# A change to a kernel

A Trainium2 kernel in Tile for eight cores. Each change is traced through the code before it is run; then its result is given, and at the end why.

## The inputs

From the reference program:

~~~python
D_MODEL = 2048
BATCH = 1
SEQ = 256
DEPTH = 1
N_MIXERS = 3
N_HEADS = 16
HEAD_DIM = D_MODEL // N_HEADS
D_FF = 4 * D_MODEL
CONV_WIDTH = 31
MOBA_BLOCK = 256
MOBA_TOPK = 3
MOBA_Q_CHUNK = 16
FOX_Q_BLOCK = 128
NORM_EPS = 1e-6
NEG_INF = -1e30
LAYER_MIXERS = tuple(i % N_MIXERS for i in range(DEPTH))
N_CONV = LAYER_MIXERS.count(0)
N_MOBA = LAYER_MIXERS.count(1)
N_FOX = LAYER_MIXERS.count(2)
kernel_name = 'hybrid_conv_moba_fox_decoder'
_drawn_inputs = setup_float32
def setup_float32(seed: int = 0) -> dict:
    key = jax.random.key(0)
    ks = iter(jax.random.split(key, 32))
    d = D_MODEL
    sd = d ** -0.5
    return {
        'x': _normal(next(ks), (BATCH, SEQ, d), 1.0),
        'c': _normal(next(ks), (BATCH, d), 1.0),
        'norm1_g': 1.0 + _normal(next(ks), (DEPTH, d), 0.02),
        'norm2_g': 1.0 + _normal(next(ks), (DEPTH, d), 0.02),
        'mod_w': _normal(next(ks), (DEPTH, d, 6 * d), 0.5 * sd),
        'mod_b': _normal(next(ks), (DEPTH, 6 * d), 0.02),
        'mlp_w1': _normal(next(ks), (DEPTH, d, D_FF), sd),
        'mlp_w2': _normal(next(ks), (DEPTH, D_FF, d), D_FF ** -0.5),
        'conv_w_in': _normal(next(ks), (N_CONV, d, 2 * d), sd),
        'conv_b_in': _normal(next(ks), (N_CONV, 2 * d), 0.02),
        'conv_dw_w': _normal(next(ks), (N_CONV, CONV_WIDTH, d), CONV_WIDTH ** -0.5),
        'conv_dw_b': _normal(next(ks), (N_CONV, d), 0.02),
        'conv_ln_g': 1.0 + _normal(next(ks), (N_CONV, d), 0.02),
        'conv_ln_b': _normal(next(ks), (N_CONV, d), 0.02),
        'conv_w_out': _normal(next(ks), (N_CONV, d, d), sd),
        'conv_b_out': _normal(next(ks), (N_CONV, d), 0.02),
        'moba_w_qkv': _normal(next(ks), (N_MOBA, d, 3 * d), sd),
        'moba_q_g': 1.0 + _normal(next(ks), (N_MOBA, HEAD_DIM), 0.02),
        'moba_k_g': 1.0 + _normal(next(ks), (N_MOBA, HEAD_DIM), 0.02),
        'moba_w_o': _normal(next(ks), (N_MOBA, d, d), sd),
        'fox_w_in': _normal(next(ks), (N_FOX, d, 4 * d + N_HEADS), sd),
        'fox_b_f': 2.0 + _normal(next(ks), (N_FOX, N_HEADS), 0.5),
        'fox_q_g': 1.0 + _normal(next(ks), (N_FOX, HEAD_DIM), 0.02),
        'fox_k_g': 1.0 + _normal(next(ks), (N_FOX, HEAD_DIM), 0.02),
        'fox_w_o': _normal(next(ks), (N_FOX, d, d), sd),
    }
def setup_float32(seed=0):
    import zlib
    import numpy as np
    out = dict(_drawn_inputs(seed))
    spreads = {}
    factors = {'norm1_g': 4.607,
     'norm2_g': 3.335,
     'conv_b_in': 4.783,
     'conv_ln_g': 4.246,
     'conv_ln_b': 4.767,
     'conv_b_out': 2.942,
     'conv_dw_b': 7.004}
    for name, (base, spread) in spreads.items():
        noise = np.random.default_rng([zlib.crc32(name.encode()), seed]).standard_normal(out[name].shape)
        drawn = base * np.exp(spread * noise) if base else spread * noise
        out[name] = jnp.asarray(drawn.astype(out[name].dtype))
    for name, factor in factors.items():
        out[name] = (out[name] * factor).astype(out[name].dtype)
    return out
def setup_inputs():
    return {k: jnp.asarray(v).astype(jnp.bfloat16) for k, v in setup_float32(0).items()}
~~~

## The kernel

This version passes the check below.

~~~python
from concourse import mybir
import concourse.bass as bass
from concourse.masks import make_identity
BF = mybir.dt.bfloat16
F32 = mybir.dt.float32
AF = mybir.ActivationFunctionType
OP = mybir.AluOpType
AX = mybir.AxisListType
GROUPS = [list(range(8))]
ALL = ("core_a", "core_b", "hbm")
TAPS = 31
EPS = 1e-6
R_DW, R_MODB, R_BIN, R_N1, R_N2, R_DWB, R_LNG, R_LNB, R_BOUT, NROWS = 0, 31, 37, 39, 40, 41, 42, 43, 44, 45
def input_shard_spec():
    return {
        "x": (None, None, ALL),
        "norm1_g": (None, ALL),
        "norm2_g": (None, ALL),
        "conv_dw_w": (None, None, ALL),
        "conv_dw_b": (None, ALL),
        "conv_ln_g": (None, ALL),
        "conv_ln_b": (None, ALL),
        "conv_b_out": (None, ALL),
        "conv_w_out": (None, None, ALL),
        "mlp_w1": (None, None, ALL),
        "mlp_w2": (None, ALL, None),
    }
def sync_dep(tc, frm, to, reason):
    tc.add_manual_dep(
        frm.ins, to.ins.name,
        mybir.DependencyInfo(mybir.DependencyClass.Sync, mybir.DependencyReason.DATA),
        reason=reason,
    )
def kernel(tc, ins, outs):
    ET = mybir.EngineType
    with (
        tc.sbuf_pool(name="wts", bufs=1) as wp,
        tc.sbuf_pool(name="act", bufs=1) as ap,
        tc.sbuf_pool(name="tmp", bufs=2) as tp,
        tc.psum_pool(name="acc", bufs=6) as accp,
        tc.psum_pool(name="misc", bufs=2) as mp,
        tc.manual_schedule(engines={ET.PE, ET.Activation, ET.DVE, ET.Pool, ET.SP}),
    ):
        build(tc, ins, outs[0], wp, ap, tp, accp, mp)
def build(tc, ins, out, wp, ap, tp, accp, mp):
    nc = tc.nc
    V, A, T, P, S = nc.vector, nc.scalar, nc.tensor, nc.gpsimd, nc.sync
    if True:
        def acc(name):
            return accp.tile([128, 512], F32, tag="acc", name=name)
        def misc(name, dt=F32, cols=512):
            return mp.tile([128, cols], dt, tag="misc", name=name)
        def small(name, n=2):
            return ap.tile([128, n], F32, name=name)
        x_own = ap.tile([128, 2, 256], BF, name="x_own")
        c_row = ap.tile([16, 128], BF, name="c_row")
        crow = ap.tile([40, 256], BF, name="crow")
        crow2 = ap.tile([5, 256], BF, name="crow2")
        S.dma_start(out=x_own[:], in_=ins["x"][0].rearrange("(b p) d -> p b d", p=128))
        A.dma_start(out=c_row[:], in_=ins["c"][0].rearrange("(k p) -> k p", p=128))
        pid = S.partition_id()
        dummy = small("dummy", 1)
        V.memset(dummy[:], 0.0)
        A.activation(dummy[:], dummy[:], AF.Silu)
        ident = ap.tile([128, 128], BF, name="ident")
        make_identity(nc, ident[:])
        cpad = ap.tile([128, 16, 32], BF, name="cpad")
        V.memset(cpad[:], 0.0)
        ones_c = ap.tile([128, 1], BF, name="ones_c")
        V.memset(ones_c[:], 1.0 / 2048)
        ones_f = small("ones_f", 1)
        V.memset(ones_f[:], 1.0)
        u_pad = ap.tile([128, 2, 288], BF, name="u_pad")
        V.memset(u_pad[:, :, 0:32], 0.0)
        hs = ap.tile([128, 2, 258], BF, name="hs")
        V.memset(hs[:, :, 257:258], 0.0)
        shpad = ap.tile([128, 16, 32], BF, name="shpad")
        V.memset(shpad[:], 0.0)
        identf = ap.tile([128, 128], F32, name="identf")
        V.tensor_copy(identf[:], ident[:])
        id32 = ap.tile([128, 32], BF, name="id32")
        with nc.allow_low_precision("a 0/1 pattern"):
            V.tensor_reduce(id32[:], ident[:].rearrange("p (j c) -> p c j", j=4), AX.X, OP.add)
        modSC = wp.tile([128, 16, 256], BF, tag="ma", name="modSC")
        modSH = wp.tile([128, 16, 256], BF, tag="mb", name="modSH")
        w_in = wp.tile([128, 16, 2, 256], BF, tag="w16", name="w_in")
        w_out = wp.tile([128, 16, 256], BF, name="w_out")
        modG1 = wp.tile([128, 16, 256], BF, name="modG1")
        w1 = wp.tile([128, 16, 1024], BF, name="w1")
        mw = ins["mod_w"][0].rearrange("(k p) n -> p k n", p=128)
        loads = []
        LIMIT = 3 * 512 * 1024
        def load(dst, src, gate=None):
            d = S.dma_start(out=dst, in_=src)
            n = 2
            for e in dst.shape:
                n *= e
            tot = n
            for dd, m in reversed(loads):
                tot += m
                if tot > LIMIT:
                    sync_dep(tc, d, dd, "throttle")
                    break
            if gate is not None:
                sync_dep(tc, d, gate, "exchange first")
            loads.append((d, n))
            return d
        def load_mod(dst, chunk, gate=None):
            for q in range(2):
                load(dst[:, 8 * q:8 * q + 8, :], mw[:, 8 * q:8 * q + 8, bass.ds(pid * 256 + 2048 * chunk, 256)],
                     gate if q == 0 else None)
        wi = ins["conv_w_in"][0].rearrange("(k p) (h n) -> p k h n", p=128, h=2)
        def load_win(k0, k1, gate=None):
            for h in range(2):
                load(w_in[:, k0:k1, h, :], wi[:, k0:k1, h, bass.ds(pid * 256, 256)], gate)
                gate = None
        wo = ins["conv_w_out"][0].rearrange("(k p) n -> p k n", p=128)
        w1r = ins["mlp_w1"][0].rearrange("(k p) n -> p k n", p=128)
        w1v = w1r.rearrange("p (r i) n -> p i r n", i=2)
        w1t = w1.rearrange("p (r i) n -> p i r n", i=2)
        w2r = ins["mlp_w2"][0].rearrange("(k p) n -> p k n", p=128)
        S.dma_start(out=crow[R_MODB:R_MODB + 6, :],
                    in_=ins["mod_b"][0].rearrange("(j d) -> j d", j=6)[:, bass.ds(pid * 256, 256)])
        S.dma_start(out=crow[R_N1:R_N1 + 1, :], in_=ins["norm1_g"][:, :])
        load_mod(modSC, 1)
        S.dma_start(out=crow[R_DW:R_DW + 31, :], in_=ins["conv_dw_w"][0])
        S.dma_start(out=crow[R_BIN:R_BIN + 2, :],
                    in_=ins["conv_b_in"][0].rearrange("(j d) -> j d", j=2)[:, bass.ds(pid * 256, 256)])
        ex = ap.tile([128, 4096], BF, name="ex")
        xT_all = ex.rearrange("p (r j t) -> p r j t", r=8, j=2)
        v_all = ex.rearrange("p (j r t) -> p j r t", r=8, j=2)
        o_all = ex.rearrange("p (q r t) -> p q r t", r=8, q=2)
        sx_all = ap.tile([128, 8, 2], F32, name="sx_all")
        m_all = ap.tile([128, 8, 2], F32, name="m_all")
        sh_all = ap.tile([128, 8, 2], F32, name="sh_all")
        ln_all = ap.tile([128, 8, 4], F32, name="ln_all")
        h_all = ap.tile([128, 2, 8, 258], BF, name="h_all")
        s2_all = ap.tile([128, 8, 2], F32, name="s2_all")
        recv = ap.tile([128, 2, 8, 256], BF, name="recv")
        with tc.collective(
            replica_groups=GROUPS, sems=18,
            shared_outs=[ex[:], sx_all[:], m_all[:], sh_all[:], ln_all[:], h_all[:], s2_all[:], recv[:]],
        ) as cc:
            sems = list(cc.sems)
            def gather(dst, src, pattern="R p f -> S p R f"):
                sem = sems.pop(0)
                n = cc.remote_dma_broadcast_einops(dst, src, remote_sem=sem, repeat=pattern)
                cc.wait_inc(sem, n, acquire=[dst])
            def mv_part(ps, w, n, lhs, ks):
                for k in ks:
                    g = k % 4
                    T.matmul(ps[32 * g:32 * g + 32, 0:n], lhsT=lhs[:, k, :], rhs=w[:, k, 0:n],
                             start=(k < 4), stop=(k >= 12), tile_position=(0, 32 * g))
            def mv_rows(ps, n, name):
                rows = tp.tile([128, 512], F32, tag="mrows", name="mr_" + name)
                A.copy(rows[:, 0:n], ps[:, 0:n])
                return rows
            def mv_cols(rows, n, name):
                cp = misc("mc_" + name)
                for b in range(n // 128):
                    T.matmul(cp[:, b:b + 1], lhsT=rows[:, 128 * b:128 * b + 128], rhs=ones_f[:], start=True, stop=True)
                return cp
            def modvec(w, name):
                ps = misc("mv_" + name)
                mv_part(ps, w, 256, cpad, range(16))
                return mv_cols(mv_rows(ps, 256, name), 256, name)
            def row_bcast(ps, col0, col):
                T.transpose(ps[:, col0:col0 + 128], col.to_broadcast([128, 128]), identf[:])
            def rstd_cols(dst, mean_sq, name):
                t = small("rt_" + name)
                V.tensor_scalar(t[:], mean_sq, EPS, None, OP.add)
                A.activation(t[:], t[:], AF.Sqrt)
                V.reciprocal(dst, t[:])
            xT = ap.tile([128, 2, 256], BF, name="xT")
            xps = misc("xps", BF, 1024)
            for j in range(2):
                for b in range(2):
                    T.transpose(xps[:, 256 * j + 128 * b:256 * j + 128 * b + 128],
                                x_own[:, b, 128 * j:128 * j + 128], ident[:])
            cps = misc("cps", BF, 1024)
            T.transpose(cps[:, 0:16], c_row[:], ident[0:16, 0:16])
            A.activation(cpad[:, :, 0], cps[:, 0:16], AF.Silu)
            xT_copy = V.tensor_copy(xT[:], xps[:, 0:512].rearrange("p (j t) -> p j t", j=2))
            gather(xT_all[:].rearrange("p r j t -> p r (j t)"), xT[:].rearrange("p j t -> p (j t)"))
            sx = small("sx")
            junk = ap.tile([128, 256], F32, name="junk")
            for b in range(2):
                A.activation(junk[:], x_own[:, b, :], AF.Square, scale=2048 ** -0.5, accum_out=sx[:, b:b + 1])
            gather(sx_all[:], sx[:])
            A.activation(dummy[:], dummy[:], AF.Sqrt)
            load_win(0, 2, xT_copy)
            ccol = ap.tile([128, 2, NROWS], F32, name="ccol")
            def con(row, j=None):
                return ccol[:, :, row] if j is None else ccol[:, j, row:row + 1]
            kps = misc("kps", BF, 1024)
            for j in range(2):
                T.transpose(kps[:, 64 * j:64 * j + 40], crow[:, 128 * j:128 * j + 128], ident[0:40, 0:40])
            V.tensor_copy(ccol[:, :, 0:40], kps[:, 0:128].rearrange("p (j n) -> p j n", j=2)[:, :, 0:40])
            mA = modvec(modSC, "sc1")
            mcol = small("mcol")
            m1 = small("m1")
            V.tensor_scalar(m1[:], con(R_MODB + 1), 1.0, None, OP.add)
            V.tensor_tensor(mcol[:], mA[:, 0:2], m1[:], OP.add)
            m_op = V.tensor_tensor(mcol[:], mcol[:], con(R_N1), OP.mult)
            gather(m_all[:], mcol[:])
            load_win(2, 5, m_op)
            load_win(5, 8)
            load_mod(modSH, 0)
            load_win(8, 12)
            load_win(12, 16)
            for r, n in ((R_N2, "norm2_g"), (R_DWB, "conv_dw_b"),
                         (R_LNG, "conv_ln_g"), (R_LNB, "conv_ln_b"), (R_BOUT, "conv_b_out")):
                S.dma_start(out=crow2[r - 40:r - 39, :], in_=ins[n][:, :])
            diag = ap.tile([128, 2, TAPS, 32], BF, name="diag")
            for j in range(2):
                P.tensor_tensor(diag[:, j], id32[:].unsqueeze(1).to_broadcast([128, TAPS, 32]),
                                ccol[:, j, R_DW:R_DW + TAPS].unsqueeze(2).to_broadcast([128, TAPS, 32]), OP.mult)
            sxt = small("sxt")
            V.tensor_reduce(sxt[:], sx_all[:].rearrange("p r b -> p b r"), AX.X, OP.add)
            r1 = small("r1")
            rstd_cols(r1[:], sxt[:], "x")
            A.activation(dummy[:], dummy[:], AF.Sigmoid)
            rps = misc("rps")
            for b in range(2):
                row_bcast(rps, 128 * b, r1[:, b:b + 1])
            rstd1 = ap.tile([128, 256], F32, name="rstd1")
            V.tensor_copy(rstd1[:], rps[:, 0:256])
            xg = ap.tile([128, 8, 2, 256], BF, name="xg")
            for r in range(8):
                for j in range(2):
                    V.scalar_tensor_tensor(xg[:, r, j, :], xT_all[:, r, j, :], m_all[:, r, j:j + 1], rstd1[:],
                                           OP.mult, OP.mult)
            u_ps = {}
            for j in range(2):
                for h in range(2):
                    u_ps[h, j] = acc(f"u{h}{j}")
            def s1(j, h, k):
                T.matmul(u_ps[h, j][:, 0:256], lhsT=w_in[:, k, h, 128 * j:128 * j + 128],
                         rhs=xg[:, k // 2, k % 2, :], start=(k == 0), stop=(k == 15))
            def s1_k(ks):
                for k in ks:
                    for j in range(2):
                        for h in range(2):
                            s1(j, h, k)
            s1_k(range(8))
            mS = modvec(modSH, "sh1")
            shcol = small("shcol")
            V.tensor_tensor(shcol[:], mS[:, 0:2], con(R_MODB + 0), OP.add)
            gather(sh_all[:], shcol[:])
            V.tensor_copy(shpad[:, :, 0], sh_all[:].rearrange("p r j -> p (r j)"))
            s1_k(range(8, 12))
            kps2 = misc("kps2", BF, 1024)
            for j in range(2):
                T.transpose(kps2[:, 8 * j:8 * j + 5], crow2[:, 128 * j:128 * j + 128], ident[0:5, 0:5])
            V.tensor_copy(ccol[:, :, 40:45], kps2[:, 0:16].rearrange("p (j n) -> p j n", j=2)[:, :, 0:5])
            win_f = w_in[:].rearrange("p k h n -> p k (h n)")
            bps = misc("bps")
            mv_part(bps, win_f, 512, shpad, range(12))
            for k in range(12, 16):
                for h in (1, 0):
                    s1(0, h, k)
            mv_part(bps, win_f, 512, shpad, range(12, 16))
            brow = mv_rows(bps, 512, "b")
            for k in range(12, 16):
                for h in (1, 0):
                    s1(1, h, k)
            bcs = mv_cols(brow, 512, "b")
            bcol = small("bcol", 4)
            V.tensor_tensor(bcol[:].rearrange("p (h j) -> p j h", h=2),
                            bcs[:, 0:4].rearrange("p (h j) -> p j h", h=2), ccol[:, :, R_BIN:R_BIN + 2], OP.add)
            for q in range(2):
                load(w_out[:, 8 * q:8 * q + 8, :], wo[:, 8 * q:8 * q + 8, :])
            load_mod(modG1, 2)
            modB = [wp.tile([128, 16, 256], BF, tag=("ma", "mb")[q], name=f"modB{q}") for q in range(2)]
            sg = [ap.tile([128, 256], F32, name=f"sg{j}") for j in range(2)]
            for j in range(2):
                A.activation(sg[j][:], u_ps[1, j][:, 0:256], AF.Sigmoid, bias=bcol[:, 2 + j:3 + j])
            A.activation(dummy[:], dummy[:], AF.Sqrt)
            pts, cvs = [], []
            for j in range(2):
                glu_op = V.scalar_tensor_tensor(u_pad[:, j, 30:286], u_ps[0, j][:, 0:256], bcol[:, j:j + 1], sg[j][:],
                                                OP.add, OP.mult)
                cps = [acc(f"cp{j}{q}") for q in range(4)]
                for s in range(8):
                    for i in range(4):
                        for g in range(4):
                            k = 4 * s + g
                            if k < TAPS:
                                T.matmul(cps[i][32 * g:32 * g + 32, 0:256], lhsT=diag[32 * i:32 * i + 32, j, k, :],
                                         rhs=u_pad[32 * i:32 * i + 32, j, k:k + 256],
                                         start=(s == 0), stop=(k + 4 >= TAPS), tile_position=(32 * i, 32 * g))
                pt = ap.tile([128, 1024], BF, name=f"pt{j}")
                pts.append((pt, cps))
            load_mod(modB[0], 4, glu_op)
            vf = ap.tile([128, 2, 256], F32, name="vf")
            st_ps = misc("st_ps")
            first = True
            for j in range(2):
                pt, cps = pts[j]
                for i in range(4):
                    (A.copy if i % 2 == 0 else V.tensor_copy)(pt[:, 256 * i:256 * i + 256], cps[i][:, 0:256])
                cv = misc(f"cv{j}")
                for i in range(4):
                    T.matmul(cv[32 * i:32 * i + 32, 0:256], lhsT=id32[:], rhs=pt[:, 256 * i:256 * i + 256],
                             start=True, stop=True, tile_position=(0, 32 * i))
                v16 = tp.tile([128, 256], BF, tag="v16", name="v16")
                q16 = tp.tile([128, 256], BF, tag="q16", name="q16")
                V.tensor_scalar(v16[:], cv[:, 0:256], con(R_DWB, j), None, OP.add)
                q_op = A.activation(q16[:], cv[:, 0:256], AF.Square, bias=con(R_DWB, j))
                A.activation(vf[:, j, :], cv[:, 0:256], AF.Identity, bias=con(R_DWB, j))
                for s, src in enumerate((v16, q16)):
                    for b in range(2):
                        cidx = 4 * j + 2 * s + b
                        T.matmul(st_ps[:, cidx:cidx + 1], lhsT=src[:, 128 * b:128 * b + 128], rhs=ones_c[:],
                                 start=True, stop=True)
            st = small("st", 4)
            V.tensor_copy(st[:], st_ps[:, 0:4])
            V.tensor_tensor(st[:], st[:], st_ps[:, 4:8], OP.add)
            gather(ln_all[:], st[:])
            lt = small("lt", 4)
            V.tensor_reduce(lt[:], ln_all[:].rearrange("p r b -> p b r"), AX.X, OP.add)
            mu2 = small("mu2")
            V.tensor_tensor(mu2[:], lt[:, 0:2], lt[:, 0:2], OP.mult)
            var = small("var")
            V.tensor_tensor(var[:], lt[:, 2:4], mu2[:], OP.subtract)
            V.tensor_scalar(var[:], var[:], 0.0, EPS, OP.max, OP.add)
            sd = small("sd")
            A.activation(sd[:], var[:], AF.Sqrt)
            A.activation(dummy[:], dummy[:], AF.Silu)
            lps = misc("lps")
            for b in range(2):
                row_bcast(lps, 128 * b, lt[:, b:b + 1])
            z = [ap.tile([128, 256], F32, name=f"z{j}") for j in range(2)]
            rl = small("rl")
            V.reciprocal(rl[:], sd[:])
            lps2 = misc("lps2")
            for b in range(2):
                row_bcast(lps2, 128 * b, rl[:, b:b + 1])
            for j in range(2):
                V.tensor_tensor(z[j][:], vf[:, j, :], lps[:, 0:256], OP.subtract)
            vT = ap.tile([128, 2, 256], BF, name="vT")
            for j in range(2):
                V.tensor_tensor(z[j][:], z[j][:], lps2[:, 0:256], OP.mult)
                v_op = A.activation(vT[:, j, :], z[j][:], AF.Silu, bias=con(R_LNB, j), scale=con(R_LNG, j))
                gather(v_all[:, j], vT[:, j, :])
            A.activation(dummy[:], dummy[:], AF.Sqrt)
            load_mod(modB[1], 3, v_op)
            for q in range(2):
                load(w1t[:, 0, 2 * q:2 * q + 2, :], w1v[:, 0, 2 * q:2 * q + 2, :])
            mG1 = modvec(modG1, "g1")
            g1p = small("g1p")
            V.scalar_tensor_tensor(g1p[:], mG1[:, 0:2], 1.0, con(R_MODB + 2), OP.add, OP.add)
            gb = small("gb")
            V.tensor_tensor(gb[:], g1p[:], con(R_BOUT), OP.mult)
            xb = ap.tile([128, 2, 256], F32, name="xb")
            for i in range(2):
                V.tensor_scalar(xb[:, i, :], xT[:, i, :], gb[:, i:i + 1], None, OP.add)
            mB = modvec(modB[0], "sc2")
            sc2 = small("sc2")
            V.tensor_tensor(sc2[:], mB[:, 0:2], con(R_MODB + 4), OP.add)
            gs2 = small("gs2")
            V.scalar_tensor_tensor(gs2[:], sc2[:], 1.0, con(R_N2), OP.add, OP.mult)
            gg = small("gg")
            V.tensor_tensor(gg[:], g1p[:], gs2[:], OP.mult)
            xbg = ap.tile([128, 2, 256], F32, name="xbg")
            for i in range(2):
                V.tensor_scalar(xbg[:, i, :], xb[:, i, :], gs2[:, i:i + 1], None, OP.mult)
            y_ps = [acc(f"y{i}") for i in range(2)]
            def wout_mm(i, j, r):
                T.matmul(y_ps[i][:, 0:256], lhsT=w_out[:, 2 * r + j, 128 * i:128 * i + 128], rhs=v_all[:, j, r, :],
                         start=(j == 0 and r == 0), stop=(j == 1 and r == 7))
            for r in range(8):
                for i in range(2):
                    wout_mm(i, 0, r)
            ps = misc("mv_sh2")
            mv_part(ps, modB[1], 256, cpad, range(16))
            sh2r = mv_rows(ps, 256, "sh2")
            for r in range(8):
                wout_mm(0, 1, r)
            mB = mv_cols(sh2r, 256, "sh2")
            V.tensor_tensor(hs[:, :, 256], mB[:, 0:2], con(R_MODB + 3), OP.add)
            for r in range(8):
                wout_mm(1, 1, r)
            x1T = ap.tile([128, 2, 256], F32, name="x1T")
            s2_ps = misc("s2_ps")
            for i in range(2):
                h_op = V.scalar_tensor_tensor(hs[:, i, 0:256], y_ps[i][:, 0:256], gg[:, i:i + 1], xbg[:, i, :],
                                              OP.mult, OP.add)
                gather(h_all[:, i], hs[:, i, :])
            for i in range(2):
                V.scalar_tensor_tensor(x1T[:, i, :], y_ps[i][:, 0:256], g1p[:, i:i + 1], xb[:, i, :], OP.mult, OP.add)
                sq = tp.tile([128, 256], BF, tag="sq", name="sq")
                A.activation(sq[:], x1T[:, i, :], AF.Square)
                for b in range(2):
                    T.matmul(s2_ps[:, 2 * i + b:2 * i + b + 1], lhsT=sq[:, 128 * b:128 * b + 128], rhs=ones_c[:],
                             start=True, stop=True)
            s2 = small("s2")
            V.tensor_copy(s2[:], s2_ps[:, 0:2])
            V.tensor_tensor(s2[:], s2[:], s2_ps[:, 2:4], OP.add)
            gather(s2_all[:], s2[:])
            gate = h_op
            for i in range(2):
                for q in range(2 * (1 - i), 4):
                    load(w1t[:, i, 2 * q:2 * q + 2, :], w1v[:, i, 2 * q:2 * q + 2, :], gate)
                    gate = None
            w2t = [wp.tile([128, 4, 2048], BF, tag=("w16", "w2b")[q], name=f"w2_{q}") for q in range(2)]
            modG2 = wp.tile([128, 16, 256], BF, tag="ma", name="modG2")
            for f in range(8):
                load(w2t[f // 4][:, f % 4, :], w2r[:, f, :])
            load_mod(modG2, 5)
            x1t = ap.tile([128, 2, 256], F32, name="x1t")
            for b in range(2):
                xp = misc("xp")
                for i in range(2):
                    T.transpose(xp[:, 128 * i:128 * i + 128], x1T[:, i, 128 * b:128 * b + 128], identf[:])
                V.tensor_copy(x1t[:, b, :], xp[:, 0:256])
            u2 = ap.tile([128, 8, 256], BF, name="u2")
            def w1_mm(ps, f, i, r, start, stop):
                T.matmul(ps[:, 0:257], lhsT=w1[:, 2 * r + i, 128 * f:128 * f + 128], rhs=h_all[:, i, r, 0:257],
                         start=start, stop=stop)
            rstd2 = ap.tile([128, 256], F32, name="rstd2")
            def w1_post(ps, f):
                b = tp.tile([128, 1], F32, tag="b1", name="b1")
                z = tp.tile([128, 256], F32, tag="z1", name="z1")
                V.tensor_copy(b[:], ps[:, 256:257])
                V.tensor_tensor(z[:], ps[:, 0:256], rstd2[:], OP.mult)
                V.tensor_scalar(z[:], z[:], b[:], 0.0, OP.add, OP.max)
                A.activation(u2[:, f, :], z[:], AF.Square)
            f_ps = [acc(f"f{f}") for f in range(6)]
            for r in range(8):
                for f in range(6):
                    w1_mm(f_ps[f], f, 0, r, r == 0, False)
            s2t = small("s2t")
            V.tensor_reduce(s2t[:], s2_all[:].rearrange("p r b -> p b r"), AX.X, OP.add)
            r2 = small("r2")
            rstd_cols(r2[:], s2t[:], "2")
            r2ps = misc("r2ps")
            for b in range(2):
                row_bcast(r2ps, 128 * b, r2[:, b:b + 1])
            V.tensor_copy(rstd2[:], r2ps[:, 0:256])
            for f in range(6):
                for r in range(8):
                    w1_mm(f_ps[f], f, 1, r, False, r == 7)
                w1_post(f_ps[f], f)
            for f in range(6, 8):
                ps = acc(f"f{f}")
                for i in range(2):
                    for r in range(8):
                        w1_mm(ps, f, i, r, i == 0 and r == 0, i == 1 and r == 7)
                w1_post(ps, f)
            part = ap.tile([128, 2, 8, 256], BF, name="part")
            w2v = [w[:].rearrange("p k (s c) -> p k s c", s=8) for w in w2t]
            def w2_mm(ps, f, b, s0, ns, c0, nc_):
                T.matmul(ps[:], lhsT=u2[:, f, 128 * b:128 * b + 128],
                         rhs=w2v[f // 4][:, f % 4, s0:s0 + ns, c0:c0 + nc_], start=(f == 0), stop=(f == 7))
            def evac(n, dst, ps):
                (A.copy if n % 2 == 0 else V.tensor_copy)(dst, ps)
            def send_piece(b, c0, n):
                sem = sems.pop(0)
                rv, pt_ = recv[:, b, :, c0:c0 + n], part[:, b, :, c0:c0 + n]
                inc = cc.remote_dma_broadcast_einops(rv, pt_, remote_sem=sem, rearrange="R p S f -> S p R f")
                cc.wait_inc(sem, inc, acquire=[rv])
            def finish_piece(b, c0, n):
                sp = misc("sum")
                for r in range(8):
                    T.matmul(sp[:, 0:n], lhsT=ident[:], rhs=recv[:, b, r, c0:c0 + n], start=(r == 0), stop=(r == 7))
                ft = tp.tile([128, 256], F32, tag="ft", name="ft")
                V.tensor_tensor(ft[:, 0:n], sp[:, 0:n], g2b[:, c0:c0 + n], OP.mult)
                fo = tp.tile([128, 256], BF, tag="fo", name="fo")
                V.tensor_tensor(fo[:, 0:n], ft[:, 0:n], x1t[:, b, c0:c0 + n], OP.add)
                gather(o_all[:, b, :, c0:c0 + n], fo[:, 0:n])
            def store(b):
                S.dma_start(out=out[0, 128 * b:128 * b + 128, :].rearrange("p (r c) -> p r c", r=8), in_=o_all[:, b])
            def half(h):
                for g in range(2):
                    ps = acc(f"o1{h}{g}")
                    for f in range(8):
                        w2_mm(ps, f, 1, 4 * g, 4, 128 * h, 128)
                    evac(g, part[:, 1, 4 * g:4 * g + 4, 128 * h:128 * h + 128],
                         ps[:].rearrange("p (s c) -> p s c", s=4))
                send_piece(1, 128 * h, 128)
            ps0 = [acc(f"o0{g}") for g in range(4)]
            for f in range(8):
                for g in range(4):
                    w2_mm(ps0[g], f, 0, 2 * g, 2, 0, 256)
            for g in range(4):
                evac(g, part[:, 0, 2 * g:2 * g + 2, :].rearrange("p s c -> p (s c)"), ps0[g][:])
            send_piece(0, 0, 256)
            half(0)
            mG2 = modvec(modG2, "g2")
            g2p = small("g2p")
            V.scalar_tensor_tensor(g2p[:], mG2[:, 0:2], 1.0, con(R_MODB + 5), OP.add, OP.add)
            g2ps = misc("g2ps")
            for i in range(2):
                row_bcast(g2ps, 128 * i, g2p[:, i:i + 1])
            g2b = ap.tile([128, 256], F32, name="g2b")
            V.tensor_copy(g2b[:], g2ps[:, 0:256])
            finish_piece(0, 0, 256)
            store(0)
            half(1)
            finish_piece(1, 0, 128)
            finish_piece(1, 128, 128)
            store(1)
~~~

## The check

Each version is built for the chip and then run in the instruction-level simulator with its race detector on. The run must end, and the outputs must be finite and agree with the reference within bounds. A version can fail by a data race, a semaphore race, a deadlock, NaN or inf, wrong values, a read of memory that it has not written, or a refusal by the build. The simulator fills memory that was never written with NaN and refuses most reads of bytes that still belong to an earlier tile. Tile gives a tile its slot at its first write; tiles of one tag take their slots in the order in which the code first writes them, while other ready work may be reordered; a deadlock over slots is found when the kernel is built.

## Change 1, to the kernel above

~~~diff
--- before.py
+++ after.py
@@ -10,7 +10,7 @@
 ALL = ("core_a", "core_b", "hbm")
 TAPS = 31
 EPS = 1e-6
-R_DW, R_MODB, R_BIN, R_N1, R_N2, R_DWB, R_LNG, R_LNB, R_BOUT, NROWS = 0, 31, 37, 39, 40, 41, 42, 43, 44, 45
+R_DW, R_BIN, R_MODB, R_N1, R_N2, R_DWB, R_LNG, R_LNB, R_BOUT, NROWS = 0, 31, 33, 39, 40, 41, 42, 43, 44, 45
 def input_shard_spec():
     return {
         "x": (None, None, ALL),
@@ -54,9 +54,10 @@
             return ap.tile([128, n], F32, name=name)
         x_own = ap.tile([128, 2, 256], BF, name="x_own")
         c_row = ap.tile([16, 128], BF, name="c_row")
-        crow = ap.tile([40, 256], BF, name="crow")
+        crow = ap.tile([33, 256], BF, name="crow")
+        crow1 = ap.tile([7, 256], BF, name="crow1")
         crow2 = ap.tile([5, 256], BF, name="crow2")
-        S.dma_start(out=x_own[:], in_=ins["x"][0].rearrange("(b p) d -> p b d", p=128))
+        A.dma_start(out=x_own[:], in_=ins["x"][0].rearrange("(b p) d -> p b d", p=128))
         A.dma_start(out=c_row[:], in_=ins["c"][0].rearrange("(k p) -> k p", p=128))
         pid = S.partition_id()
         dummy = small("dummy", 1)
@@ -64,6 +65,8 @@
         A.activation(dummy[:], dummy[:], AF.Silu)
         ident = ap.tile([128, 128], BF, name="ident")
         make_identity(nc, ident[:])
+        zero16 = ap.tile([128, 256], BF, name="zero16")
+        V.memset(zero16[:], 0.0)
         cpad = ap.tile([128, 16, 32], BF, name="cpad")
         V.memset(cpad[:], 0.0)
         ones_c = ap.tile([128, 1], BF, name="ones_c")
@@ -71,7 +74,7 @@
         ones_f = small("ones_f", 1)
         V.memset(ones_f[:], 1.0)
         u_pad = ap.tile([128, 2, 288], BF, name="u_pad")
-        V.memset(u_pad[:, :, 0:32], 0.0)
+        V.memset(u_pad[:], 0.0)
         hs = ap.tile([128, 2, 258], BF, name="hs")
         V.memset(hs[:, :, 257:258], 0.0)
         shpad = ap.tile([128, 16, 32], BF, name="shpad")
@@ -81,6 +84,8 @@
         id32 = ap.tile([128, 32], BF, name="id32")
         with nc.allow_low_precision("a 0/1 pattern"):
             V.tensor_reduce(id32[:], ident[:].rearrange("p (j c) -> p c j", j=4), AX.X, OP.add)
+        sel = ap.tile([128, 4, 32], BF, name="sel")
+        V.tensor_copy(sel[:], ident[:].rearrange("p (g c) -> p g c", g=4))
         modSC = wp.tile([128, 16, 256], BF, tag="ma", name="modSC")
         modSH = wp.tile([128, 16, 256], BF, tag="mb", name="modSH")
         w_in = wp.tile([128, 16, 2, 256], BF, tag="w16", name="w_in")
@@ -119,10 +124,11 @@
         w1v = w1r.rearrange("p (r i) n -> p i r n", i=2)
         w1t = w1.rearrange("p (r i) n -> p i r n", i=2)
         w2r = ins["mlp_w2"][0].rearrange("(k p) n -> p k n", p=128)
-        S.dma_start(out=crow[R_MODB:R_MODB + 6, :],
+        load_mod(modSC, 1)
+        S.dma_start(out=crow1[0:6, :],
                     in_=ins["mod_b"][0].rearrange("(j d) -> j d", j=6)[:, bass.ds(pid * 256, 256)])
-        S.dma_start(out=crow[R_N1:R_N1 + 1, :], in_=ins["norm1_g"][:, :])
-        load_mod(modSC, 1)
+        S.dma_start(out=crow1[6:7, :], in_=ins["norm1_g"][:, :])
+        load_win(0, 2)
         S.dma_start(out=crow[R_DW:R_DW + 31, :], in_=ins["conv_dw_w"][0])
         S.dma_start(out=crow[R_BIN:R_BIN + 2, :],
                     in_=ins["conv_b_in"][0].rearrange("(j d) -> j d", j=2)[:, bass.ds(pid * 256, 256)])
@@ -146,6 +152,10 @@
                 sem = sems.pop(0)
                 n = cc.remote_dma_broadcast_einops(dst, src, remote_sem=sem, repeat=pattern)
                 cc.wait_inc(sem, n, acquire=[dst])
+            def warm(n):
+                ps = misc("warm")
+                for _ in range(n):
+                    T.matmul(ps[:, 0:256], lhsT=ident[:], rhs=zero16[:], start=True, stop=True)
             def mv_part(ps, w, n, lhs, ks):
                 for k in ks:
                     g = k % 4
@@ -171,6 +181,11 @@
                 V.tensor_scalar(t[:], mean_sq, EPS, None, OP.add)
                 A.activation(t[:], t[:], AF.Sqrt)
                 V.reciprocal(dst, t[:])
+            sx = small("sx")
+            junk = ap.tile([128, 256], F32, name="junk")
+            for b in range(2):
+                A.activation(junk[:], x_own[:, b, :], AF.Square, scale=2048 ** -0.5, accum_out=sx[:, b:b + 1])
+            gather(sx_all[:], sx[:])
             xT = ap.tile([128, 2, 256], BF, name="xT")
             xps = misc("xps", BF, 1024)
             for j in range(2):
@@ -180,41 +195,39 @@
             cps = misc("cps", BF, 1024)
             T.transpose(cps[:, 0:16], c_row[:], ident[0:16, 0:16])
             A.activation(cpad[:, :, 0], cps[:, 0:16], AF.Silu)
-            xT_copy = V.tensor_copy(xT[:], xps[:, 0:512].rearrange("p (j t) -> p j t", j=2))
+            A.activation(dummy[:], dummy[:], AF.Sqrt)
+            V.tensor_copy(xT[:], xps[:, 0:512].rearrange("p (j t) -> p j t", j=2))
             gather(xT_all[:].rearrange("p r j t -> p r (j t)"), xT[:].rearrange("p j t -> p (j t)"))
-            sx = small("sx")
-            junk = ap.tile([128, 256], F32, name="junk")
-            for b in range(2):
-                A.activation(junk[:], x_own[:, b, :], AF.Square, scale=2048 ** -0.5, accum_out=sx[:, b:b + 1])
-            gather(sx_all[:], sx[:])
-            A.activation(dummy[:], dummy[:], AF.Sqrt)
-            load_win(0, 2, xT_copy)
             ccol = ap.tile([128, 2, NROWS], F32, name="ccol")
             def con(row, j=None):
                 return ccol[:, :, row] if j is None else ccol[:, j, row:row + 1]
-            kps = misc("kps", BF, 1024)
-            for j in range(2):
-                T.transpose(kps[:, 64 * j:64 * j + 40], crow[:, 128 * j:128 * j + 128], ident[0:40, 0:40])
-            V.tensor_copy(ccol[:, :, 0:40], kps[:, 0:128].rearrange("p (j n) -> p j n", j=2)[:, :, 0:40])
-            mA = modvec(modSC, "sc1")
-            mcol = small("mcol")
+            def const_cols(rows, n, r0, name):
+                kps = misc("kps_" + name, BF, 1024)
+                for j in range(2):
+                    T.transpose(kps[:, 64 * j:64 * j + n], rows[:, 128 * j:128 * j + 128], ident[0:n, 0:n])
+                V.tensor_copy(ccol[:, :, r0:r0 + n], kps[:, 0:128].rearrange("p (j n) -> p j n", j=2)[:, :, 0:n])
+            warm(16)
+            ps = misc("mv_sc1")
+            mv_part(ps, modSC, 256, cpad, range(8))
+            const_cols(crow1, 7, R_MODB, "1")
+            mv_part(ps, modSC, 256, cpad, range(8, 16))
             m1 = small("m1")
             V.tensor_scalar(m1[:], con(R_MODB + 1), 1.0, None, OP.add)
+            mA = mv_cols(mv_rows(ps, 256, "sc1"), 256, "sc1")
+            mcol = small("mcol")
             V.tensor_tensor(mcol[:], mA[:, 0:2], m1[:], OP.add)
             m_op = V.tensor_tensor(mcol[:], mcol[:], con(R_N1), OP.mult)
             gather(m_all[:], mcol[:])
             load_win(2, 5, m_op)
             load_win(5, 8)
+            load_win(8, 12)
             load_mod(modSH, 0)
-            load_win(8, 12)
-            load_win(12, 16)
+            load_win(12, 14)
+            load_win(14, 16)
             for r, n in ((R_N2, "norm2_g"), (R_DWB, "conv_dw_b"),
                          (R_LNG, "conv_ln_g"), (R_LNB, "conv_ln_b"), (R_BOUT, "conv_b_out")):
                 S.dma_start(out=crow2[r - 40:r - 39, :], in_=ins[n][:, :])
-            diag = ap.tile([128, 2, TAPS, 32], BF, name="diag")
-            for j in range(2):
-                P.tensor_tensor(diag[:, j], id32[:].unsqueeze(1).to_broadcast([128, TAPS, 32]),
-                                ccol[:, j, R_DW:R_DW + TAPS].unsqueeze(2).to_broadcast([128, TAPS, 32]), OP.mult)
+            warm(4)
             sxt = small("sxt")
             V.tensor_reduce(sxt[:], sx_all[:].rearrange("p r b -> p b r"), AX.X, OP.add)
             r1 = small("r1")
@@ -225,6 +238,7 @@
                 row_bcast(rps, 128 * b, r1[:, b:b + 1])
             rstd1 = ap.tile([128, 256], F32, name="rstd1")
             V.tensor_copy(rstd1[:], rps[:, 0:256])
+            warm(8)
             xg = ap.tile([128, 8, 2, 256], BF, name="xg")
             for r in range(8):
                 for j in range(2):
@@ -242,29 +256,37 @@
                     for j in range(2):
                         for h in range(2):
                             s1(j, h, k)
-            s1_k(range(8))
-            mS = modvec(modSH, "sh1")
+            s1_k(range(5))
+            const_cols(crow, 33, R_DW, "0")
+            diag = ap.tile([128, 2, 32, 32], BF, name="diag")
+            P.memset(diag[:, :, TAPS, :], 0.0)
+            for j in range(2):
+                P.tensor_tensor(diag[:, j, 0:TAPS], id32[:].unsqueeze(1).to_broadcast([128, TAPS, 32]),
+                                ccol[:, j, R_DW:R_DW + TAPS].unsqueeze(2).to_broadcast([128, TAPS, 32]), OP.mult)
+            s1_k(range(5, 10))
+            ps = misc("mv_sh1")
+            mv_part(ps, modSH, 256, cpad, range(16))
+            sh1r = mv_rows(ps, 256, "sh1")
+            s1_k(range(10, 12))
+            mS = mv_cols(sh1r, 256, "sh1")
             shcol = small("shcol")
             V.tensor_tensor(shcol[:], mS[:, 0:2], con(R_MODB + 0), OP.add)
             gather(sh_all[:], shcol[:])
             V.tensor_copy(shpad[:, :, 0], sh_all[:].rearrange("p r j -> p (r j)"))
-            s1_k(range(8, 12))
-            kps2 = misc("kps2", BF, 1024)
-            for j in range(2):
-                T.transpose(kps2[:, 8 * j:8 * j + 5], crow2[:, 128 * j:128 * j + 128], ident[0:5, 0:5])
-            V.tensor_copy(ccol[:, :, 40:45], kps2[:, 0:16].rearrange("p (j n) -> p j n", j=2)[:, :, 0:5])
+            s1_k(range(12, 14))
             win_f = w_in[:].rearrange("p k h n -> p k (h n)")
             bps = misc("bps")
             mv_part(bps, win_f, 512, shpad, range(12))
-            for k in range(12, 16):
+            for k in range(14, 16):
                 for h in (1, 0):
                     s1(0, h, k)
             mv_part(bps, win_f, 512, shpad, range(12, 16))
             brow = mv_rows(bps, 512, "b")
-            for k in range(12, 16):
+            for k in range(14, 16):
                 for h in (1, 0):
                     s1(1, h, k)
             bcs = mv_cols(brow, 512, "b")
+            const_cols(crow2, 5, R_N2, "2")
             bcol = small("bcol", 4)
             V.tensor_tensor(bcol[:].rearrange("p (h j) -> p j h", h=2),
                             bcs[:, 0:4].rearrange("p (h j) -> p j h", h=2), ccol[:, :, R_BIN:R_BIN + 2], OP.add)
@@ -276,43 +298,40 @@
             for j in range(2):
                 A.activation(sg[j][:], u_ps[1, j][:, 0:256], AF.Sigmoid, bias=bcol[:, 2 + j:3 + j])
             A.activation(dummy[:], dummy[:], AF.Sqrt)
-            pts, cvs = [], []
-            for j in range(2):
-                glu_op = V.scalar_tensor_tensor(u_pad[:, j, 30:286], u_ps[0, j][:, 0:256], bcol[:, j:j + 1], sg[j][:],
-                                                OP.add, OP.mult)
-                cps = [acc(f"cp{j}{q}") for q in range(4)]
+            pts = []
+            for j in range(2):
+                V.scalar_tensor_tensor(u_pad[:, j, 30:286], u_ps[0, j][:, 0:256], bcol[:, j:j + 1], sg[j][:],
+                                       OP.add, OP.mult)
+                cps = [(misc if j == 1 and i > 1 else acc)(f"cp{j}{i}") for i in range(4)]
                 for s in range(8):
                     for i in range(4):
-                        for g in range(4):
-                            k = 4 * s + g
-                            if k < TAPS:
-                                T.matmul(cps[i][32 * g:32 * g + 32, 0:256], lhsT=diag[32 * i:32 * i + 32, j, k, :],
-                                         rhs=u_pad[32 * i:32 * i + 32, j, k:k + 256],
-                                         start=(s == 0), stop=(k + 4 >= TAPS), tile_position=(32 * i, 32 * g))
-                pt = ap.tile([128, 1024], BF, name=f"pt{j}")
+                        T.matmul(cps[i][:, 0:259], lhsT=diag[32 * i:32 * i + 32, j, 4 * s:4 * s + 4, :],
+                                 rhs=u_pad[32 * i:32 * i + 32, j, 4 * s:4 * s + 259],
+                                 start=(s == 0), stop=(s == 7), tile_position=(32 * i, 0))
+                pt = ap.tile([128, 4, 260], BF, name=f"pt{j}")
                 pts.append((pt, cps))
-            load_mod(modB[0], 4, glu_op)
             vf = ap.tile([128, 2, 256], F32, name="vf")
-            st_ps = misc("st_ps")
-            first = True
+            st_ps = acc("st_ps")
             for j in range(2):
                 pt, cps = pts[j]
                 for i in range(4):
-                    (A.copy if i % 2 == 0 else V.tensor_copy)(pt[:, 256 * i:256 * i + 256], cps[i][:, 0:256])
-                cv = misc(f"cv{j}")
-                for i in range(4):
-                    T.matmul(cv[32 * i:32 * i + 32, 0:256], lhsT=id32[:], rhs=pt[:, 256 * i:256 * i + 256],
-                             start=True, stop=True, tile_position=(0, 32 * i))
+                    e_op = (A.copy if i % 2 == 0 else V.tensor_copy)(pt[:, i, 0:259], cps[i][:, 0:259])
+                cv = acc(f"cv{j}")
+                for g in range(4):
+                    for i in range(4):
+                        T.matmul(cv[32 * i:32 * i + 32, 0:256], lhsT=sel[:, g, :], rhs=pt[:, i, g:g + 256],
+                                 start=(g == 0), stop=(g == 3), tile_position=(0, 32 * i))
                 v16 = tp.tile([128, 256], BF, tag="v16", name="v16")
                 q16 = tp.tile([128, 256], BF, tag="q16", name="q16")
                 V.tensor_scalar(v16[:], cv[:, 0:256], con(R_DWB, j), None, OP.add)
-                q_op = A.activation(q16[:], cv[:, 0:256], AF.Square, bias=con(R_DWB, j))
+                A.activation(q16[:], cv[:, 0:256], AF.Square, bias=con(R_DWB, j))
                 A.activation(vf[:, j, :], cv[:, 0:256], AF.Identity, bias=con(R_DWB, j))
                 for s, src in enumerate((v16, q16)):
                     for b in range(2):
                         cidx = 4 * j + 2 * s + b
                         T.matmul(st_ps[:, cidx:cidx + 1], lhsT=src[:, 128 * b:128 * b + 128], rhs=ones_c[:],
                                  start=True, stop=True)
+            load_mod(modB[0], 4, e_op)
             st = small("st", 4)
             V.tensor_copy(st[:], st_ps[:, 0:4])
             V.tensor_tensor(st[:], st[:], st_ps[:, 4:8], OP.add)
@@ -337,16 +356,14 @@
             for b in range(2):
                 row_bcast(lps2, 128 * b, rl[:, b:b + 1])
             for j in range(2):
-                V.tensor_tensor(z[j][:], vf[:, j, :], lps[:, 0:256], OP.subtract)
+                z_op = V.tensor_tensor(z[j][:], vf[:, j, :], lps[:, 0:256], OP.subtract)
             vT = ap.tile([128, 2, 256], BF, name="vT")
             for j in range(2):
                 V.tensor_tensor(z[j][:], z[j][:], lps2[:, 0:256], OP.mult)
                 v_op = A.activation(vT[:, j, :], z[j][:], AF.Silu, bias=con(R_LNB, j), scale=con(R_LNG, j))
                 gather(v_all[:, j], vT[:, j, :])
             A.activation(dummy[:], dummy[:], AF.Sqrt)
-            load_mod(modB[1], 3, v_op)
-            for q in range(2):
-                load(w1t[:, 0, 2 * q:2 * q + 2, :], w1v[:, 0, 2 * q:2 * q + 2, :])
+            load_mod(modB[1], 3, z_op)
             mG1 = modvec(modG1, "g1")
             g1p = small("g1p")
             V.scalar_tensor_tensor(g1p[:], mG1[:, 0:2], 1.0, con(R_MODB + 2), OP.add, OP.add)
@@ -367,7 +384,7 @@
                 V.tensor_scalar(xbg[:, i, :], xb[:, i, :], gs2[:, i:i + 1], None, OP.mult)
             y_ps = [acc(f"y{i}") for i in range(2)]
             def wout_mm(i, j, r):
-                T.matmul(y_ps[i][:, 0:256], lhsT=w_out[:, 2 * r + j, 128 * i:128 * i + 128], rhs=v_all[:, j, r, :],
+                return T.matmul(y_ps[i][:, 0:256], lhsT=w_out[:, 2 * r + j, 128 * i:128 * i + 128], rhs=v_all[:, j, r, :],
                          start=(j == 0 and r == 0), stop=(j == 1 and r == 7))
             for r in range(8):
                 for i in range(2):
@@ -376,7 +393,7 @@
             mv_part(ps, modB[1], 256, cpad, range(16))
             sh2r = mv_rows(ps, 256, "sh2")
             for r in range(8):
-                wout_mm(0, 1, r)
+                y_op = wout_mm(0, 1, r)
             mB = mv_cols(sh2r, 256, "sh2")
             V.tensor_tensor(hs[:, :, 256], mB[:, 0:2], con(R_MODB + 3), OP.add)
             for r in range(8):
@@ -398,9 +415,9 @@
             V.tensor_copy(s2[:], s2_ps[:, 0:2])
             V.tensor_tensor(s2[:], s2[:], s2_ps[:, 2:4], OP.add)
             gather(s2_all[:], s2[:])
-            gate = h_op
+            gate = y_op
             for i in range(2):
-                for q in range(2 * (1 - i), 4):
+                for q in range(4):
                     load(w1t[:, i, 2 * q:2 * q + 2, :], w1v[:, i, 2 * q:2 * q + 2, :], gate)
                     gate = None
             w2t = [wp.tile([128, 4, 2048], BF, tag=("w16", "w2b")[q], name=f"w2_{q}") for q in range(2)]
@@ -438,8 +455,11 @@
             for b in range(2):
                 row_bcast(r2ps, 128 * b, r2[:, b:b + 1])
             V.tensor_copy(rstd2[:], r2ps[:, 0:256])
+            for r in range(6):
+                for f in range(6):
+                    w1_mm(f_ps[f], f, 1, r, False, False)
             for f in range(6):
-                for r in range(8):
+                for r in (6, 7):
                     w1_mm(f_ps[f], f, 1, r, False, r == 7)
                 w1_post(f_ps[f], f)
             for f in range(6, 8):
@@ -471,22 +491,28 @@
                 gather(o_all[:, b, :, c0:c0 + n], fo[:, 0:n])
             def store(b):
                 S.dma_start(out=out[0, 128 * b:128 * b + 128, :].rearrange("p (r c) -> p r c", r=8), in_=o_all[:, b])
-            def half(h):
+            def evac_half(h, ps):
                 for g in range(2):
-                    ps = acc(f"o1{h}{g}")
-                    for f in range(8):
-                        w2_mm(ps, f, 1, 4 * g, 4, 128 * h, 128)
                     evac(g, part[:, 1, 4 * g:4 * g + 4, 128 * h:128 * h + 128],
-                         ps[:].rearrange("p (s c) -> p s c", s=4))
+                         ps[g][:].rearrange("p (s c) -> p s c", s=4))
                 send_piece(1, 128 * h, 128)
             ps0 = [acc(f"o0{g}") for g in range(4)]
-            for f in range(8):
+            ps1 = [acc(f"o10{g}") for g in range(2)]
+            for f in range(7):
                 for g in range(4):
                     w2_mm(ps0[g], f, 0, 2 * g, 2, 0, 256)
+                for g in range(2):
+                    w2_mm(ps1[g], f, 1, 4 * g, 4, 0, 128)
             for g in range(4):
+                w2_mm(ps0[g], 7, 0, 2 * g, 2, 0, 256)
                 evac(g, part[:, 0, 2 * g:2 * g + 2, :].rearrange("p s c -> p (s c)"), ps0[g][:])
             send_piece(0, 0, 256)
-            half(0)
+            for g in range(2):
+                w2_mm(ps1[g], 7, 1, 4 * g, 4, 0, 128)
+            evac_half(0, ps1)
+            ps2 = [acc(f"o11{g}") for g in range(2)]
+            for f in range(8):
+                w2_mm(ps2[0], f, 1, 0, 4, 128, 128)
             mG2 = modvec(modG2, "g2")
             g2p = small("g2p")
             V.scalar_tensor_tensor(g2p[:], mG2[:, 0:2], 1.0, con(R_MODB + 5), OP.add, OP.add)
@@ -497,7 +523,9 @@
             V.tensor_copy(g2b[:], g2ps[:, 0:256])
             finish_piece(0, 0, 256)
             store(0)
-            half(1)
+            for f in range(8):
+                w2_mm(ps2[1], f, 1, 4, 4, 128, 128)
+            evac_half(1, ps2)
             finish_piece(1, 0, 128)
             finish_piece(1, 128, 128)
             store(1)
~~~

### Trace

1. Hunks in order.
- The row map puts R_BIN at 31 and R_MODB at 33; `crow` shrinks to 33 rows and `crow1` [7,256] is new.
- `x_own` loads on the Activation queue.
- `zero16` and `sel` are new, and `u_pad` is memset whole.
- mod_b and norm1 go to `crow1`; `load_win(0, 2)` moves up without its gate.
- `warm(n)` writes a misc tile that nothing reads.
- The sx gather now precedes the xT gather.
- `const_cols` replaces two transposes and is called three times.
- modvec for sc1 and sh1 is opened up; the s1 ranges and load order change.
- `diag` has 32 taps, with a Pool memset for tap 31.
- The conv becomes M=128, N=259 with shifted sums; cp12 and cp13 use misc, while st_ps and cv use acc.
- Gates become e_op, z_op and y_op, and the w1 loads are regrouped.
- The w1 and w2 matmul loops are reordered, with ps1 and ps2 opened earlier.

2. Does every constant still land in its column? `crow` rows 0..30 are dw and 31..32 conv_b_in: 33 rows, all written. `const_cols(crow, 33, R_DW, "0")` fills ccol 0..32. `crow1` rows 0..5 are mod_b and row 6 is norm1, filling 33..39; R_MODB+5 = 38 and R_N1 = 39. `crow2` fills 40..44. Transposes go to kps columns 64j..64j+n, and only 0:n of each is read. The Trainium skill says an odd bf16 transpose zeroes the half-word after its end: column 33, 7 or 5 of the block, none of them read. All bytes are accounted for.

3. Is ccol written before each read? m1 reads column 34 after the "1" call. diag reads 0..30 after the "0" call. bcol reads 31..32 after "0". R_DWB is read in the conv, after "2". R_N2 and R_BOUT come later still. Closed by program order plus Tile's tracked dependencies.

4. Can the SP queue block on something that needs a later load? m_op needs modSC, crow1 (both issued before `load_win(2, 5, m_op)`) and cpad from c_row on the Activation queue. e_op needs all of w_in, modSH, crow and crow2, all issued earlier. z_op needs the ln gather, which needs only the conv. y_op needs w_out, modG1, modB[0] and modB[1]; the last is issued after z_op, ahead of the w1 loads. The throttle waits only on older loads: modSC is two 512 KiB pieces and the first w_in two 128 KiB pieces, 1.25 MiB, under LIMIT. No cycle.

5. misc has two slots. First sequence: xps, cps, warm, mv_sc1, kps_1, mc_sc1. warm takes a slot when xps or cps has been copied out; mv_sc1 takes the next; kps_1 opens while mv_sc1 is still open, so warm must be free, and its only accessors are finished matmuls. mc_sc1's matmuls read the rows that `A.copy` in mv_rows makes from mv_sc1, so mv_sc1's slot is free by then. Then warm, rps, warm, kps_0, mv_sh1, mc_sh1, bps, mc_b, kps_2. kps_2 needs bps's slot, freed by `A.copy` in mv_rows; VectorE copies kps_2 before bcol reads mc_b, so neither waits on the other. cp12 and cp13 then take the two slots after bcol.

6. acc has six slots. u00, u10, u01, u11 hold four. cp00 and cp01 use the two free; cp02 and cp03 need two u tiles, and both Sigmoid reads (u_ps[1,0], u_ps[1,1]) plus glu j=0 free three. cp10 and cp11 need the third of those and u_ps[0,1], freed by glu j=1, which precedes their matmuls and needs no conv result. Occupancy is then six. cv0 is first written after the four cp0 evacuations; st_ps follows, though its tile() call comes first; then cv1. No stall is left: evacuations on ScalarE and VectorE wait only on conv matmuls already issued.

7. Does the new conv compute the same sum? First trip s=0, i=0: lhsT is diag[0:32, j, 0:4, :], K=32 and M=128, rhs u_pad 0:259. Partition 32g+c accumulates tap 4s+g times u_pad[c, 4s+t']. Middle s=3: taps 12..15, columns 12:271. Last s=7: taps 28..31, columns 28:287, inside 288. Tap 31 is zeroed by `P.memset(diag[:, :, TAPS, :], 0.0)`, and columns 286..287 are zero through the whole memset, so no NaN is multiplied by zero. `sel[p,g,c]` is 1 where p = 32g+c, and rhs pt[:, i, g:g+256] supplies the shift g; g=3 ends at 259, the evacuated width. Tap k thus reads u_pad[t+k], as before.

8. PSUM rules for it: 259 fp32 is 1036 bytes, within a bank. The four row tiles i write four different tiles cps[i], hence different banks; the Trainium skill's PSUM page says that different row tiles are not able to access the same bank at the same time, which does not occur among these four. For cv the four column tiles share one bank in different quadrants, so each `start=(g == 0)` clears bits only in its own quadrant. st_ps's single-shot columns accumulate nothing, so cleared bits are harmless.

9. Are the s1 groups complete? 0..4, 5..9, 10..11, 12..13 for both j, then 14..15 for j=0 and for j=1: each k once, start at 0, stop at 15. The loads 2..5, 5..8, 8..12, 12..14, 14..16 cover w_in.

10. w1: i=0 over eight r, then i=1 r 0..5, then 6 and 7 with stop at 7; only one start per bank. Loads q 0..3 for both i cover all of w1. `gate = y_op` needs an instruction with `.ins`; wout_mm now returns it.

11. Output: ps0 (4) plus ps1 (2) fill six acc slots, in first-write order, after the f tiles are read by w1_post on VectorE. f runs 0..6 and then 7 for each. ps2[0] takes a slot that an evacuation of ps0 frees; ps2[1] is written later, after further evacuations. part and recv regions are distinct per piece.

12. Collectives: sx, xT, m, sh, ln, 2 v, 2 h, s2, 3 sends and 3 o gathers make 16 of 18 semaphores, in the same order on every core. Reuse of ex for v_all is still behind the ln exchange, and each core sends ln after its xg reads are done. Reuse for o_all is behind the received pieces.

13. Space: zero16 512, sel 256, crow1 512, diag 128 and pt 64 bytes add about 1.5 KiB. The wts pool is 96 KiB and act plus tmp come to roughly 95 KiB, well below 208 KiB.

14. Forecast: no fault was followed to a failure. The riskiest new access is the conv read to column 287 against the padded tap; the whole `u_pad` memset and `P.memset(diag[:, :, TAPS, :], 0.0)` close it. Residual doubt lies in the builder taking the three-dimensional lhsT. A pass is expected.

Verdict before the run: it passes the check (chance of passing: 85 in 100).

### Result

The version passed the check.

## Why change 1 passed

A near version read memory that it had not written, or went out of bounds:

~~~text
concourse.bass_interp.WorkerFailure: Worker process crashed during simulation: 3 (exit code 1), 5 (exit code 1), 8 (exit code 1)
Worker 3 raised RuntimeError: Attempt to read data for sbuf tensor ccol_192 (id: 40) accessed memory that's uninitialized
(The other workers' errors are in this exception's `raised`, and on stderr.)
~~~

From that version to this one:

~~~diff
--- before.py
+++ after.py
@@ -228,9 +228,4 @@
                          (R_LNG, "conv_ln_g"), (R_LNB, "conv_ln_b"), (R_BOUT, "conv_b_out")):
                 S.dma_start(out=crow2[r - 40:r - 39, :], in_=ins[n][:, :])
-            diag = ap.tile([128, 2, 32, 32], BF, name="diag")
-            P.memset(diag[:, :, TAPS, :], 0.0)
-            for j in range(2):
-                P.tensor_tensor(diag[:, j, 0:TAPS], id32[:].unsqueeze(1).to_broadcast([128, TAPS, 32]),
-                                ccol[:, j, R_DW:R_DW + TAPS].unsqueeze(2).to_broadcast([128, TAPS, 32]), OP.mult)
             warm(4)
             sxt = small("sxt")
@@ -264,4 +259,9 @@
             s1_k(range(5))
             const_cols(crow, 33, R_DW, "0")
+            diag = ap.tile([128, 2, 32, 32], BF, name="diag")
+            P.memset(diag[:, :, TAPS, :], 0.0)
+            for j in range(2):
+                P.tensor_tensor(diag[:, j, 0:TAPS], id32[:].unsqueeze(1).to_broadcast([128, TAPS, 32]),
+                                ccol[:, j, R_DW:R_DW + TAPS].unsqueeze(2).to_broadcast([128, TAPS, 32]), OP.mult)
             s1_k(range(5, 10))
             ps = misc("mv_sh1")
~~~

The place likeliest to break was the moved weight row. Columns 0..32 of `ccol` now come only from `const_cols(crow, 33, R_DW, "0")`, which stands after `s1_k(range(5))`; the earlier call writes only 33..39.

The Pool multiply reads `ccol[:, j, R_DW:R_DW + TAPS]`, columns 0..30. In this version it follows the "0" call, so Tile sees the VectorE copy as the earlier writer and orders Pool behind it.

In the near version the `diag` block stood before `warm(4)`, ahead of that call. No write to columns 0..30 came before the read in the code, so there was nothing for Tile to wait on. The message, "sbuf tensor ccol_192 ... accessed memory that's uninitialized", names the tensor but not the instruction. The multiply must be the reader, since its block's position is all that differs and nothing else in the block reads `ccol`.

The original kernel was safe at the early place because its one copy filled `ccol[:, :, 0:40]` beforehand. The deciding rule comes from the code and the message: a tracked dependency follows program order, so a read written before its producer gets none. The new padded tap also holds: the whole `u_pad` memset and `P.memset(diag[:, :, TAPS, :], 0.0)` cover it.

The trace in hindsight. Step 3 decided it: "diag reads 0..30 after the "0" call", the very order that the near version breaks.

Two slips. Step 14 is false in "the conv read to column 287". At s=7 the slice is 28:287, so the last column read is 286; the memset covers it either way. Step 9's list of loads starts at 2 and does not cover `w_in` alone; `load_win(0, 2)`, issued earlier, supplies k 0 and 1.

The other counts hold on recount: 33 rows, 1.25 MiB of early loads, 16 of 18 semaphores, 1472 bytes of growth.

The result settles step 14's doubt on the three-dimensional `lhsT`: the builder takes it. It also settles that the slot orders of steps 5, 6 and 11 do not deadlock, which is found when the kernel is built. Those orders on a chip were not run.

To carry over. When one fill of a constants tile is split into several calls and some move later, list the column range each call writes and check that every reader of those columns stands after that call in the code.
